# A change to a kernel

A Trainium2 kernel in raw Bass. Each change is traced through the code before it is run; then its result is given, and at the end why.

## The inputs

From the reference program:

~~~python
D_MODEL = 1024
BATCH = 1
SEQ = 128
DEPTH = 2
DEC_BATCH = 1
DEC_SEQ = 256
PAST_LEN = 128
GRID_W = 64
EPS = 1e-6
CONV_CH = 512
CONV_WIDTH = 31
N_Q_HEADS = 8
N_KV_HEADS = 2
Q_PER_KV = N_Q_HEADS // N_KV_HEADS
HEAD_DIM = 128
Q_BLOCK = 128
ROPE_THETA = 10000.0
ATTN_WIDTH = N_Q_HEADS * HEAD_DIM
KV_WIDTH = N_KV_HEADS * HEAD_DIM
IN0_WIDTH = 2 * CONV_CH + ATTN_WIDTH + 2 * KV_WIDTH
OUT0_WIDTH = CONV_CH + ATTN_WIDTH
SPLIT0 = [CONV_CH, 2 * CONV_CH, 2 * CONV_CH + ATTN_WIDTH, 2 * CONV_CH + ATTN_WIDTH + KV_WIDTH]
RET_HEADS = 8
RET_DK = 128
RET_DV = 256
RET_CHUNK = 128
RET_QK_WIDTH = RET_HEADS * RET_DK
RET_V_WIDTH = RET_HEADS * RET_DV
IN1_WIDTH = 2 * RET_QK_WIDTH + 3 * RET_V_WIDTH
SPLIT1 = [RET_QK_WIDTH, 2 * RET_QK_WIDTH, 2 * RET_QK_WIDTH + RET_V_WIDTH, 2 * RET_QK_WIDTH + 2 * RET_V_WIDTH]
N_GROUPS = 4
EXPERTS_PER_GROUP = 4
N_EXPERTS = N_GROUPS * EXPERTS_PER_GROUP
EXPERT_FF = 512
TOP_K = 2
~~~

The reference program's inputs, by name, type and shape:

~~~text
x_prompt: float32 [1, 128, 1024]
x_sample: float32 [1, 256, 1024]
cache_k0: float32 [1, 2, 128, 128]
cache_v0: float32 [1, 2, 128, 128]
state_ret_fwd1: float32 [1, 8, 128, 256]
state_ret_bwd1: float32 [1, 8, 128, 256]
c: float32 [1, 1024]
c_ctx: float32 [1024]
norm_mix_g0: float32 [1024]
mod_w0: float32 [1024, 6144]
mod_b0: float32 [6144]
in_w0: float32 [1024, 2560]
conv_w0: float32 [31, 512]
conv_b0: float32 [512]
conv_norm_g0: float32 [512]
conv_norm_b0: float32 [512]
q_norm_g0: float32 [128]
k_norm_g0: float32 [128]
out_w0: float32 [1536, 1024]
norm_ffn_g0: float32 [1024]
moe_grp_w0: float32 [1024, 4]
moe_grp_b0: float32 [4]
moe_rtr_w0: float32 [4, 1024, 4]
moe_rtr_b0: float32 [4, 4]
moe_w_gate0: float32 [16, 1024, 512]
moe_w_up0: float32 [16, 1024, 512]
moe_w_down0: float32 [16, 512, 1024]
norm_mix_g1: float32 [1024]
mod_w1: float32 [1024, 6144]
mod_b1: float32 [6144]
in_w1: float32 [1024, 8192]
ret_decay_fwd1: float32 [8]
ret_decay_bwd1: float32 [8]
out_w1: float32 [2048, 1024]
norm_ffn_g1: float32 [1024]
moe_grp_w1: float32 [1024, 4]
moe_grp_b1: float32 [4]
moe_rtr_w1: float32 [4, 1024, 4]
moe_rtr_b1: float32 [4, 4]
moe_w_gate1: float32 [16, 1024, 512]
moe_w_up1: float32 [16, 1024, 512]
moe_w_down1: float32 [16, 512, 1024]
final_norm_g: float32 [1024]
~~~

## The kernel

This version passes the check below. Parts that the changes do not touch are left out, as marked.

~~~python
from contextlib import ExitStack
import numpy as np
import concourse.bass as bass
from concourse import mybir
F32 = mybir.dt.float32
I32 = mybir.dt.int32
U32 = mybir.dt.uint32
ALU = mybir.AluOpType
ACT = mybir.ActivationFunctionType
AX = mybir.AxisListType.X
P = 128
D = 1024
KD = D // P
# ... lines 14 to 33 left out
NG, EG, NE = 4, 4, 16
PAIRS = NE // 2
FF = 512
# ... lines 37 to 40 left out
DIRECT = PAIRS - 2
# ... lines 42 to 45 left out
C_ID, C_ONE, C_IOTA, C_UPPER = 0, 128, 256, 320
# ... lines 47 to 97 left out
def moe_slots(order):
    n = len(order)
    return [order[(c if c < LANDING + n else c + 1) % n] for c in range(6 * PAIRS - 1)]
def put_moe(layer):
    places = dict(zip(range(1, 6 * PAIRS), moe_slots(MOE_SLOTS[layer])))
    places[0] = APART
    for c in [*range(1, NSLOT + 1), 0, *range(NSLOT + 1, 6 * PAIRS)]:
# ... lines 105 to 111 left out
    use = [("mod", 0, c) for c in range(MODS)] + [("in", 0, 0), ("in", 0, 1)]
# ... lines 113 to 157 left out
def unit_counts(l, p):
    n, d = OVS * (PAIRS * l + p), OVS * (2 * l + max(p - DIRECT, 0))
    return [n * STEPS[0][i] + d * (STEPS[1][i] - STEPS[0][i]) for i in range(3)] + [n - d, (OVS + 1) * (PAIRS * l + p)]
# ... lines 161 to 179 left out
def backbone_kernel(nc, x_in, cst, par, fgain, cache_k, cache_v, st_in, mod_w, in_w, out_w, w_gate,
                    w_up, w_down, y_out, new_k, new_v, st_out):
    with ExitStack() as ctx:
# ... lines 183 to 186 left out
        PS = ctx.enter_context(nc.psum_tensor("PS", [P, 8, 512], F32))
# ... lines 188 to 191 left out
        C = sb("C", [P, C_ALL])
# ... lines 193 to 197 left out
        counts = sb("counts", [P, PAIRS], I32)
        idx = sb("idx", [P, PAIRS], U32)
        idx2 = sb("idx2", [P, 2, TT], U32)
        brow = sb("brow", [P, PAIRS], I32)
        AREA = LOW + 2 * SLOT
        area = sb("area", [P, AREA])
        ident, ones = C[:, C_ID:C_ID + P], C[:, C_ONE:C_ONE + P]
# ... lines 205 to 229 left out
        h, G, hid, hidT = m(TT, D), m(2, D), m(FF), m(4, P)
        sel, sel_ov = m(TT, P), m(TT, P)
        gd, ge, cd, oh, es, es2, o1, o2, ed = (m(TT, 4) for _ in range(9))
        em, mem, ke = m(TT, 16), m(TT, 16), m(TT, 16)
        row, cntf, pre, brows = m(2, TT), m(PAIRS), m(PAIRS), m(NE)
# ... lines 235 to 237 left out
        diag_f = G.rearrange("p a b -> p (a b)").rearrange("p (c k j) -> p c k j", c=2, k=KD)
        hc = cutter((hT.rearrange("p a b -> p (a b)"), KD * NT))
        gT, gT_ov, y_ov = hc(KD, P), hc(KD, P), hc(D)
        over = y_ov[:, 0:TT * NE * OVS].rearrange("p (a b) -> p a b", b=OVS)
        more = y_ov[:, 512:512 + PAIRS * OVS].rearrange("p (a b) -> p a b", b=OVS)
        tri = y_ov[:, 640:640 + PAIRS * PAIRS].rearrange("p (a b) -> p a b", b=PAIRS)
# ... lines 244 to 247 left out
        y1, y2 = ([[back[l][:, c, :], back[l][:, 2 + c, :], G[:, c, :]] for l in range(2)] for c in range(2))
# ... lines 249 to 303 left out
        sel_ready, idx_mm, idx_ready, h_stored, gath_mm, gath_copied, egate_mm, eup_mm, silu_done, hid_ready = map(sem, (
            "sel_ready", "idx_mm", "idx_ready", "h_stored", "gath_mm", "gath_copied", "egate_mm", "eup_mm", "silu_done",
# ... lines 306 to 312 left out
        yd_filled, combined, selw_ready, selT_mm, selT_copied, y_gated, scat_mm, x_added = map(sem, (
            "yd_filled", "combined", "selw_ready", "selT_mm", "selT_copied", "y_gated", "scat_mm", "x_added"))
# ... lines 315 to 345 left out
        def released(eng, i):
# ... lines 347 to 349 left out
            elif kind == "in":
                eng.wait_ge(proj_mm, JOBS[(l, c, CB - 1 if l == 0 and c < 2 else TT - 1)])
            elif kind == "out" and l == 0:
                s = [1, 2, 0].index(c)
                eng.wait_ge(out_slot if s < 2 else out_mm, s + 1 if s < 2 else 6)
            elif kind == "out":
                eng.wait_ge(out_mm, 6 + OUT_NO[("out", c, 5)])
            else:
                eng.wait_ge(expert_free[c % 6 // 2], PAIRS * l + c // 6 + 1)
        block = ctx.enter_context(nc.Block())
        @block.sync
        def _(sp):
# ... lines 362 to 368 left out
            def kept(l, k):
                if l == 0 and k == 5:
                    sp.wait_ge(out_slot, 2)
                elif l == 0 and k > 5:
# ... lines 373 to 375 left out
                elif l == 1 and k == SUMS:
                    sp.wait_ge(proj_mm, LAST_JOB)
                    sp.wait_ge(sums_done, 6 * len(STEPS1) - 4)
                elif l == 1 and k == 4:
                    sp.wait_ge(mix_ready, 6)
                    sp.wait_ge(rB_mm, TT * 6)
                elif l == 1 and k == 6:
# ... lines 383 to 385 left out
                elif l == 1 and k > 4:
# ... lines 387 to 390 left out
            for i, (kind, l, c) in enumerate(STREAM):
# ... lines 392 to 394 left out
                if kind != "moe":
# ... lines 396 to 398 left out
                    elif kind == "in":
# ... lines 400 to 405 left out
                else:
                    if c == 0:
                        sp.wait_ge(x_ready, TT * (2 * l + 1))
                        for half, dst in enumerate((gate_row, G)):
# ... lines 410 to 416 left out
            sp.wait_ge(expert_free[2], 2 * PAIRS - 1)
# ... lines 418 to 423 left out
        def _(pe):
# ... lines 425 to 456 left out
            def turn_tile(s, t):
                pe.wait_ge(xn_ready, TT * s + t + 1)
                for half in range(2):
                    if t == 2 and s:
                        pe.wait_ge(hT_act if half and s != 2 else hT_dve, TT * s + 2)
                    for i in range(4):
                        k = 4 * half + i
                        mm = pe.transpose(PS[:, turn_bank(s, t, half), i * P:(i + 1) * P], xn[:, t, k * P:(k + 1) * P], ident)
# ... lines 465 to 507 left out
            for n in range(3 * TT):
# ... lines 509 to 514 left out
                for i, hd in enumerate(heads):
                    mm = pe.transpose(PS[:, n % 3, i * P:(i + 1) * P], qk[:, t, hd, :], ident)
                if c == 2 and t == 0:
                    for i in range(KH):
                        mm = pe.transpose(PS[:, n % 3, (KH + i) * P:(KH + i + 1) * P], kc[:, i, :], ident)
# ... lines 520 to 523 left out
            for u in range(TT * QH + 3):
# ... lines 525 to 533 left out
                if 2 <= u < TT * QH + 2:
# ... lines 535 to 537 left out
                    for i in range(1 if w < QH else 3):
                        mm = pe.transpose(PS[:, 5 + w % 2, i * P:(i + 1) * P], pr[:, w % 3, i * P:(i + 1) * P], ident)
# ... lines 540 to 557 left out
            def conv_tokens(t):
                if t == 2:
                    pe.wait_ge(z_ready, 1)
                for b in range(CB):
                    mm = pe.transpose(PS[:, 6 + t % 2, b * P:(b + 1) * P], cv[:, b, TOKCOL[t]:TOKCOL[t] + P], ident)
                mm.then_inc(ln_mm, 1)
            def conv_back(t):
# ... lines 565 to 567 left out
                for b in range(CB):
                    mm = pe.transpose(PS[:, (7, 6, 7)[t], b * P:(b + 1) * P], z[:, t, b * P:(b + 1) * P], ident)
                mm.then_inc(zT_mm, 1)
            def out0(n):
                i = INDEX[("out", 0, (1, 2, 0)[n])]
                arrived(pe, i)
                for t in range(TT):
                    if n == 2:
                        pe.wait_ge(aT_ready, t + 1)
                    for half in range(2):
                        for k in range(4):
                            lhs = aT[:, k, cols(t)] if n == 2 else oT[:, 4 * n + k, cols(t)]
                            mm = pe.matmul(PS[:, 2 * t + half, :], lhs, wslot(i)[:, k, half * 512:half * 512 + 512],
                                           start=n == 0 and k == 0, stop=n == 2 and k == 3)
                        if n == 2:
                            mm.then_inc(out_mm, 1)
                if n < 2:
                    mm.then_inc(out_slot, 1)
            conv_tokens(0)
            conv_tokens(1)
            out0(0)
            conv_tokens(2)
            conv_back(0)
            out0(1)
            conv_back(1)
            conv_back(2)
            out0(2)
            def experts(l):
                s = 2 * l + 1
                norm_turn(s)
                for kk in range(2):
                    for j in range(4):
                        o = V_RW + 160 * l + 20 * (4 * kk + j)
                        mm = pe.matmul(PS[32 * j:32 * j + 32, 1, 0:NT], V[:, o:o + 32], hT[:, 4 * kk + j, :],
                                       start=kk == 0, stop=kk == 1)
                mm.then_inc(router_part, 1)
                pe.wait_ge(router_copied, l + 1)
                for t in range(TT):
                    mm = pe.matmul(PS[:, 2, 20 * t:20 * t + 20], parts[:, t, :], C[:, C_SEL20:C_SEL20 + 20],
                                   start=True, stop=True)
                mm.then_inc(router_mm, 1)
                for t in range(TT):
                    for half in range(2):
                        if t == 2:
                            pe.wait_ge(h_copied, 6 * l + half + 1)
                        for i in range(4):
                            mm = pe.transpose(PS[:, 4 + 2 * (t % 2) + half, i * P:(i + 1) * P],
                                              hT[:, 4 * half + i, cols(t)], ident)
                        mm.then_inc(hback_mm, 1)
                pe.wait_ge(mem_ready, l + 1)
                for t in range(TT):
                    for v in range(t + 1):
                        mm = pe.matmul(PS[:, 3, 16 * t:16 * t + 16], C[:, C_UPPER:C_UPPER + P] if v == t else ones,
                                       mem[:, v, :], start=v == 0, stop=v == t)
                for v in range(TT):
                    mm = pe.matmul(PS[:, 3, 48:64], ones, mem[:, v, :], start=v == 0, stop=v == TT - 1)
                mm.then_inc(rank_mm, 1)
                pe.wait_ge(h_copied, 6 * l + 6)
                base = PAIRS * l
                def here(c):
                    i = INDEX[("moe", l, c)]
                    arrived(pe, i)
                    if PLACE[i] == APART:
                        return [v.rearrange("p a b -> p (a b)")[:, 512 * k:512 * k + 512] for v in (gate_row, G) for k in range(4)]
                    w = wslot(i)
                    return [w[:, k, :] for k in range(4 if c % 6 >= 4 else KD)]
                def token_rows(p):
                    pe.wait_ge(early_ready, 2 * l + p - DIRECT + 1)
                    for t in range(TT):
# ... lines 637 to 649 stand in the diff
                            mm = pe.matmul(PS[64 * e:64 * e + 64, j, :], g[:, k, 64 * e:64 * e + 64],
                                           W[e][k], start=k == 0, stop=k == KD - 1)
                    return mm
                def hid_turn():
                    for i in range(4):
                        mm = pe.transpose(PS[:, 4, i * P:(i + 1) * P], hid[:, i * P:(i + 1) * P], ident)
                    return mm
                def down(half, W):
                    for k in range(4):
                        for e in range(2):
                            mm = pe.matmul(PS[64 * e:64 * e + 64, 5 + half, :], hidT[:, k, 64 * e:64 * e + 64],
                                           W[e][k][:, half * 512:half * 512 + 512], start=k == 0, stop=k == 3)
                    return mm
                def gather(half, pick):
                    for i in range(4):
                        k = 4 * half + i
                        for t in range(TT):
                            mm = pe.matmul(PS[:, 2 + half, i * P:(i + 1) * P], h[:, t, k * P:(k + 1) * P],
                                           pick[:, t, :], start=t == 0, stop=t == TT - 1)
                    return mm
                def turn_picks(pick):
                    for t in range(TT):
                        mm = pe.transpose(PS[:, 7, t * P:(t + 1) * P], pick[:, t, :], ident)
                    return mm
                def scatter(p, n):
                    t, half = BACK[n]
                    return pe.matmul(PS[:, BACK_BANK[p - DIRECT][n], :], selT[:, t, :],
                                     ygate[cnd(t)][:, half * 512:half * 512 + 512], start=True, stop=True)
                def up_few(j, W):
                    for k in range(KD):
                        for half in range(2):
                            for e in range(2):
                                o = 64 * half + OVC * e
                                mm = pe.matmul(PS[o:o + OVC, j, 0:HALF], gT_few[:, k, OVC * e:OVC * e + OVC],
                                               W[e][k][:, half * HALF:half * HALF + HALF], start=k == 0, stop=k == KD - 1)
                    return mm
                def down_few(W):
                    for k in range(4):
                        for half in range(2):
                            for e in range(2):
                                o = 64 * half + OVC * e
                                mm = pe.matmul(PS[o:o + OVC, 5, :], hidT[:, k % 2, 64 * (k // 2) + OVC * e:64 * (k // 2) + OVC * e + OVC],
                                               W[e][k][:, half * 512:half * 512 + 512], start=k == 0, stop=k == 3)
                    return mm
                def unit(p, a, b, c, e, W):
                    pe.wait_ge(ov_picks, e + 1)
                    for k in range(KD):
                        for t in range(TT):
                            mm = pe.matmul(PS[:, 2, k * UROWS:(k + 1) * UROWS], h[:, t, k * P:(k + 1) * P],
                                           sel_ov[:, t, 0:UROWS], start=t == 0, stop=t == TT - 1)
                    mm.then_inc(ov_pe, 1)
                    pe.wait_ge(ov_act, b + 1)
                    if p >= DIRECT:
                        pe.wait_ge(x_added, 6 * (2 * l + p - DIRECT) + 6)
                    up_few(0, W[0:2]).then_inc(ov_pe, 1)
                    up_few(1, W[2:4]).then_inc(ov_pe, 1)
                    if p >= DIRECT:
                        pe.wait_ge(ov_dve, c + 1)
                        turn_picks(sel_ov).then_inc(ov_pe, 1)
                    pe.wait_ge(ov_dve, c + (1 if p < DIRECT else 2))
                    for i in range(2):
                        mm = pe.transpose(PS[:, 4, i * P:(i + 1) * P], hid[:, i * P:(i + 1) * P], ident)
                    mm.then_inc(ov_pe, 1)
                    pe.wait_ge(ov_act, b + 3)
                    down_few(W[4:6]).then_inc(ov_pe, 1)
                    if p >= DIRECT:
                        for t, bank in FEW_BACK:
                            pe.wait_ge(ov_dve, c + (3 if t else 4))
                            for half in range(2):
                                q = slice(64 * half, 64 * half + UROWS)
                                mm = pe.matmul(PS[:, bank + half, :], selT[q, t, :], ygate[cnd(t)][q, 0:512],
                                               start=True, stop=True)
                            if t:
                                mm.then_inc(ov_pe, 1)
                        mm.then_inc(ov_pe, 1)
                def pair(p):
                    g, direct = base + p, p >= DIRECT
                    a, b, c, _, e = unit_counts(l, p)
                    da, db, dc = STEPS[direct]
                    d = 2 * l + p - DIRECT
                    pe.wait_ge(gath_copied, 2 * g + 2)
                    if p == 2:
                        pe.wait_ge(gate_copied, 4 * s + 4)
                    W = [here(6 * p), here(6 * p + 1)]
# ... lines 734 to 745 stand in the diff
                        pe.wait_ge(selw_ready, d + 1)
                        turn_picks(sel).then_inc(selT_mm, 1)
                    if p == 0:
                        pe.wait_ge(counts_ready, l + 1)
# ... lines 750 to 755 stand in the diff
                        gate_rows(s, (0, 1, 2, 3), [0])
                        pe.wait_ge(gath_copied, 2 * g + 4)
                        gate_rows(s, (0, 1, 2, 3), [1])
                    W += [here(6 * p + 4), here(6 * p + 5)]
                    pe.wait_ge(hidT_copied, g + 1)
                    need(pe, y_copied, 2 * (DIRECT * l + min(p, DIRECT)))
                    need(pe, ov_act, b)
                    for half in range(2):
# ... lines 764 to 769 stand in the diff
                            scatter(p, n6).then_inc(scat_mm, 1)
                    with pe.If(n > CAP):
                        if p + 1 < PAIRS:
                            pe.wait_ge(gath_copied, 2 * g + 4)
                        if direct:
                            pe.wait_ge(x_added, 6 * d + 2)
                        else:
                            pe.wait_ge(y_copied, 2 * (DIRECT * l + p) + 2)
                        unit(p, a, b, c, e, W)
                        with pe.If(n < CAP + OVC + 1):
                            pe.wait_ge(ov_pe, a + da)
                            pe.sem_inc(ov_pe, da * (OVS - 1))
                        with pe.Else():
                            with pe.Fori(1, OVS) as u:
                                with pe.If(n > u * OVC + CAP):
                                    unit(p, u * da + a, u * db + b, u * dc + c, u + e, W)
                                with pe.Else():
                                    pe.wait_ge(ov_pe, u * da + a)
                                    pe.sem_inc(ov_pe, da)
                                pe.nop()
                        pe.nop()
                    with pe.Else():
                        need(pe, ov_pe, a)
                        pe.sem_inc(ov_pe, da * OVS)
                    pe.nop()
                pe.wait_ge(sel_ready, DIRECT * l + 1)
                gather(0, sel).then_inc(gath_mm, 1)
                pe.wait_ge(counts_ready, l + 1)
                gather(1, sel).then_inc(gath_mm, 1)
                for p in range(PAIRS):
                    pair(p)
            experts(0)
            turn_tile(2, 0)
            turn_tile(2, 1)
            def out1(j, part, ks):
                i, t, half = INDEX[("out", 1, j)], part // 2, part % 2
                for k in ks:
                    mm = pe.matmul(PS[:, UNTIL[("out", j, part)] % 3, :], mixT[:, k, cols(t)],
                                   wslot(i)[:, k, half * 512:half * 512 + 512], start=k == 0, stop=k == 3)
                return mm
            def bank_free(n):
                if n >= 3:
                    kind, st, t = SHARED[n - 3]
                    if kind == "job":
                        pe.wait_ge(job_copied, COPY_NO[SHARED[n - 3]])
                    elif kind == "out":
                        pe.wait_ge(out_add, OUT_NO[SHARED[n - 3]])
                    elif t == 0:
                        pe.wait_ge(prod_copied, 2 * PAIR_NO[st] + 2)
                    else:
                        pe.wait_ge(sums_done, 6 * PAIR_NO[st] + 3 * t)
            def product(n, j, lhs, rhs):
                for k in range(4):
                    mm = pe.matmul(PS[:, n % 3, j * HALF:(j + 1) * HALF], lhs(k), rhs(k), start=k == 0, stop=k == 3)
                return mm
            for ev in RET:
                kind, a, b = ev
                if ev in UNTIL:
                    n = UNTIL[ev]
                    bank_free(n)
                if kind == "job" and ev not in UNTIL:
                    w, m = wslot(INDEX[("in", 1, a)]), PAIR_NO[a]
                    first, second, third = (UNTIL[("prod", a, i)] for i in range(3))
                    if b == 1:
                        bank_free(first)
                        product(first, 0, lambda k: hT[:, k, cols(1)], lambda k: w[:, k, 0:HALF])
# ... lines 836 to 850 left out
                elif kind == "job":
                    i = INDEX[("in", 1, a)]
                    arrived(pe, i)
                    if a == "q0":
                        if b == 1:
                            turn_tile(2, 2)
                        elif b == 0:
# ... lines 858 to 861 left out
                elif kind == "out":
# ... lines 863 to 865 left out
                elif kind == "half":
# ... lines 867 to 870 left out
                elif kind == "gate":
                    gate_rows(2, [3, 4, 5, 6])
                elif kind == "turn":
# ... lines 874 to 877 left out
                    for t in range(TT):
                        for j, src in enumerate((qtok, ktok)):
                            need(pe, turn_copied, 6 * a + 2 * t + j - 1 if t else 0)
                            for i in range(4):
                                mm = pe.transpose(PS[:, 3 + j, i * P:(i + 1) * P], src[:, t, i * P:(i + 1) * P], ident)
                            mm.then_inc(turn_mm, 1)
                elif kind == "A":
# ... lines 885 to 900 left out
                elif kind == "B":
# ... lines 902 to 918 left out
                elif kind == "C":
# ... lines 920 to 922 left out
                    for t in range(TT):
                        for i in range(2):
                            mm = pe.transpose(PS[:, 6 + t // 2, (t % 2 * 2 + i) * P:(t % 2 * 2 + i + 1) * P],
                                              mix[:, t, i * P:(i + 1) * P], ident)
# ... lines 927 to 930 left out
        def _(act):
            def mod_copies(l, chunks):
                for c in chunks:
                    if c % MODS == MODS - 1:
# ... lines 935 to 937 left out
                        act.activation(modrow[:, g % 2, :], PS[:, mod_bank(g), :], ACT.Copy).then_inc(mod_copied, 1)
# ... lines 939 to 977 left out
            def gate_copies(s, banks, rows=range(4)):
                for i in rows:
                    act.wait_ge(gate_mm, 4 * s + i + 1)
                    act.activation(gate_row[:, i // 2, (i % 2) * 512:(i % 2) * 512 + 512],
                                   PS[:, banks[i % len(banks)], :], ACT.Copy).then_inc(gate_copied, 1)
# ... lines 983 to 999 left out
            for n in range(3 * TT):
# ... lines 1001 to 1010 left out
                if c == 2:
                    act.activation(vv[:, (0, 2, 3)[t], :, :].rearrange("p a b -> p (a b)"), PS[:, n % 3, KH * HD:512], ACT.Copy)
# ... lines 1013 to 1016 left out
                for i, hd in enumerate(heads):
                    a = act.activation(qk[:, t, hd, :], PS[:, n % 3, i * HD:(i + 1) * HD], ACT.Copy,
                                       scale=stat[:, r + i:r + i + 1])
                a.then_inc(qk_copied, 1)
                for _, l, c in MODS_BEHIND[n]:
                    mod_copies(l, [c])
            gate_copies(0, (3, 4), range(2, 4))
            for i in range(KH):
                act.wait_ge(qk_copied, 3 * TT)
                act.dma_start(new_v[i], vv[:, 0, i, :]).then_inc(kv_out, 16)
                act.wait_ge(qk_ready, 2 * TT + 1)
                act.dma_start(new_k[i], qk[:, 0, QH + i, :]).then_inc(kv_out, 16)
            for n in range(3 * TT):
                c, t = n // TT, n % TT
                act.wait_ge(qkT_mm, n + 1)
                if c < 2:
                    a = act.activation(qT[:, 4 * c:4 * c + 4, cols(t)], PS[:, n % 3, :].rearrange("p (a b) -> p a b", a=4),
                                       ACT.Copy)
                else:
                    a = act.activation(kT[:, :, (0, 2, 3)[t], :],
                                       PS[:, n % 3, 0:KH * P].rearrange("p (a b) -> p a b", a=KH), ACT.Copy)
                    if t == 0:
                        a = act.activation(kT[:, :, 1, :], PS[:, n % 3, KH * P:2 * KH * P].rearrange("p (a b) -> p a b", a=KH),
                                           ACT.Copy)
                a.then_inc(qkT_copied, 1)
            preload(ACT.Exp)
            for u in range(TT * QH + 3):
                if u < TT * QH:
                    n = P if u < QH else 3 * P
                    act.wait_ge(s_max, u + 1)
                    need(act, prT_mm, u - 2)
                    act.activation(pr[:, u % 3, 0:n], PS[:, 3 + u % 2, 0:n], ACT.Exp, bias=stat[:, 46 + u % 2:47 + u % 2],
                                   scale=HD ** -0.5, accum_out=stat[:, 48 + u % 2:49 + u % 2]).then_inc(exp_done, 1)
                    if u % 3 == 0:
                        mod_copies(1, [MODS + u // 3])
                if 2 <= u < TT * QH + 2:
                    w = u - 2
                    n = P if w < QH else 3 * P
                    act.wait_ge(prT_mm, w + 1)
                    act.activation(prT[:, w % 2, 0:n], PS[:, 5 + w % 2, 0:n], ACT.Copy).then_inc(prT_copied, 1)
                if u >= 3 and (u - 3) % 4 == 3:
                    g = (u - 3) // 4
                    act.wait_ge(o_mm, g + 1)
                    act.activation(oT[:, 4 * (g % 2):4 * (g % 2) + 4, cols(g // 2)],
                                   PS[:, 7, :].rearrange("p (a b) -> p a b", a=4),
                                   ACT.Copy).then_inc(o_copied, 1)
            for t in range(TT):
                act.wait_ge(ln_var, t + 1)
                act.activation(stat[:, 58 + t % 2:59 + t % 2], stat[:, 57:58], ACT.Sqrt, bias=eps).then_inc(ln_std, 1)
            for t in range(TT):
                act.wait_ge(zT_mm, t + 1)
                for b in range(CB):
                    a = act.activation(aT[:, b, cols(t)], PS[:, (7, 6, 7)[t], b * P:(b + 1) * P], ACT.Silu,
                                       bias=V[:, V_CNB + b:V_CNB + b + 1], scale=V[:, V_CNG + b:V_CNG + b + 1])
                a.then_inc(aT_ready, 1)
            def experts(l):
                s = 2 * l + 1
                norm(s)
                act.wait_ge(router_part, l + 1)
                act.activation(parts.rearrange("p a b -> p (a b)"), PS[:, 1, 0:NT], ACT.Copy).then_inc(router_copied, 1)
                for i in range(6):
                    act.wait_ge(hback_mm, 6 * l + i + 1)
                    act.activation(h[:, i // 2, (i % 2) * 512:(i % 2) * 512 + 512], PS[:, 4 + i % 4, :],
                                   ACT.Copy).then_inc(h_copied, 1)
                act.wait_ge(route_d, 2 * l + 1)
                act.activation(ge, gd, ACT.Exp).then_inc(route_e, 1)
                act.wait_ge(route_d, 2 * l + 2)
                act.activation(rs[:, 6, :], rs[:, 5, :], ACT.Exp).then_inc(route_e, 1)
                base = PAIRS * l
                def copy2(dst, bank):
# ... lines 1087 to 1097 stand in the diff
                    act.wait_ge(ov_pe, a + 1)
                    act.activation(gT_few.rearrange("p a b -> p (a b)"), PS[:, 2, :], ACT.Copy).then_inc(ov_act, 1)
                    act.wait_ge(ov_pe, a + 2)
                    act.activation(sgate[:, 0:HALF], PS[:, 0, 0:HALF], ACT.Silu).then_inc(ov_act, 1)
                    with act.If(n < bound):
                        act.sem_inc(expert_free[0], 1)
                        act.wait_ge(ov_pe, a + 3)
                        act.sem_inc(expert_free[1], 1)
                    act.wait_ge(ov_pe, a + 4)
                    if p >= DIRECT:
                        act.activation(selT.rearrange("p a b -> p (a b)"), PS[:, 7, 0:NT], ACT.Copy)
                        act.wait_ge(ov_pe, a + 5)
                    act.activation(hidT[:, 0:2, :].rearrange("p a b -> p (a b)"), PS[:, 4, 0:HALF], ACT.Copy).then_inc(ov_act, 1)
                    if p < DIRECT:
                        act.wait_ge(ov_pe, a + 5)
                        act.wait_ge(ov_stored, stored)
                        act.activation(y_ov[:, 0:512], PS[:, 5, :], ACT.Copy).then_inc(ov_act, 1)
                        act.wait_ge(ov_act, b + 4)
                        for half in range(2):
                            act.dma_start(yd[bass.ds(at, UROWS), half * 512:half * 512 + 512],
                                          y_ov[64 * half:64 * half + UROWS, 0:512]).then_inc(ov_stored, 16)
                    else:
                        act.wait_ge(ov_pe, a + 6)
                        act.sem_inc(ov_act, 1)
                def scale_back(t):
                    act.wait_ge(y1_back[t], 16 * (l + 1))
                    act.activation(y1[l][t], y1[l][t], ACT.Identity, scale=there[:, 0, t:t + 1]).then_inc(y1_scaled, 1)
                def pair(p):
                    g, direct = base + p, p >= DIRECT
                    a, b, c, o, _ = unit_counts(l, p)
                    da, db, dc = STEPS[direct]
                    d = 2 * l + p - DIRECT
                    n = act.value_load(counts[0:1, p:p + 1], min_val=0, max_val=NT)
                    if p == PAIRS - 1:
                        for t in range(TT):
                            scale_back(t)
                    act.wait_ge(egate_mm, g + 1)
                    act.activation(sgate, PS[:, 0, :], ACT.Silu).then_inc(silu_done, 1)
                    with act.If(n < CAP + 1):
                        act.sem_inc(expert_free[0], 1)
# ... lines 1138 to 1149 stand in the diff
                    if direct:
                        act.wait_ge(down_mm, 2 * g + 2)
                    else:
                        need(act, pair_stored, 16 * (DIRECT * l + p))
                        for half in range(2):
                            act.wait_ge(down_mm, 2 * g + half + 1)
                            act.activation(ysb[:, half * 512:half * 512 + 512], PS[:, 5 + half, :],
                                           ACT.Copy).then_inc(y_copied, 1)
                        act.wait_ge(y_copied, 2 * (DIRECT * l + p) + 2)
                        if p == 0:
                            act.wait_ge(rows_ready, l + 1)
                        at = act.value_load(brow[0:1, p:p + 1], min_val=0, max_val=YROWS - P)
                        act.wait_ge(ov_stored, 32 * o + 16)
                        store(ysb, at, pair_stored)
                    with act.If(n > CAP):
                        unit(p, a, b, at + P, 32 * o + 16, n, CAP + OVC + 1)
                        with act.If(n < CAP + OVC + 1):
                            act.wait_ge(ov_act, b + db)
                            act.sem_inc(ov_act, db * (OVS - 1))
                            if not direct:
                                act.wait_ge(ov_stored, 32 * o + 48)
                                act.sem_inc(ov_stored, 32 * (OVS - 1))
                        with act.Else():
                            with act.Fori(1, OVS) as u:
                                with act.If(n > u * OVC + CAP):
                                    unit(p, u * da + a, u * db + b, at + u * UROWS + P, u * 32 + 32 * o + 16, n,
                                         u * OVC + CAP + OVC + 1)
                                with act.Else():
                                    act.wait_ge(ov_act, u * db + b)
                                    act.sem_inc(ov_act, db)
                                    if not direct:
                                        act.wait_ge(ov_stored, u * 32 + 32 * o + 16)
                                        act.sem_inc(ov_stored, 32)
                                act.nop()
                        act.sem_inc(expert_free[2], 1)
                    with act.Else():
                        act.sem_inc(expert_free[2], 1)
                        need(act, ov_act, b)
                        act.sem_inc(ov_act, db * OVS)
                        if not direct:
# ... lines 1190 to 1196 stand in the diff
            experts(0)
            norm(2)
            def load_state(a):
                for d in range(2):
                    act.dma_start(st0[:, a % 2, d, :], st_in[d][a]).then_inc(st_loaded[a % 2], 16)
            def copy_products(a):
                n, part = PAIR_NO[a], int(a[1])
                if a[0] == "q":
                    need(act, mix_ready, 4 * part)
                elif a[0] == "k":
                    need(act, kd_ready, 4 * part)
                elif a[0] == "v":
                    need(act, rB_mm, TT * 2 * (part - 1))
                else:
                    need(act, mix_ready, 2 * (part - 1))
                act.wait_ge(prod_mm, 2 * n + 1)
                need(act, sums_done, 6 * n - 4)
                act.activation(products, PS[:, UNTIL[("prod", a, 0)] % 3, :], ACT.Copy).then_inc(prod_copied, 1)
                act.wait_ge(proj_mm, JOBS[(1, a, 1)])
                act.activation(target(a)[:, 1024 + HALF:1536], PS[:, UNTIL[("prod", a, 0)] % 3, 0:HALF],
                               ACT.Copy).then_inc(prod_copied, 1)
            load_state(0)
            load_state(1)
            act.activation(dec[:, 4, :], V[:, V_DEC:V_DEC + 16], ACT.Exp).then_inc(dec_ready, 1)
            act.wait_ge(dec_ready, 2)
            lgam = dec[:, 4, :]
            for d in range(2):
                for h0, pc in ((0, (0, 1)[d]), (1, (2, 3)[d])):
                    act.activation(dec[:, h0, d * RH:(d + 1) * RH], lgam[:, d * RH:(d + 1) * RH], ACT.Exp,
                                   scale=C[:, C_POS + pc:C_POS + pc + 1])
            act.activation(dec[:, 2, :], lgam, ACT.Exp, scale=float(P)).then_inc(dec_ready, 1)
            for a in range(RH):
                for d in range(2):
                    o = (C_DF, C_DB)[d]
                    i = act.activation(masks[:, a, d, :], C[:, o:o + P], ACT.Exp, scale=lgam[:, d * RH + a:d * RH + a + 1])
                i.then_inc(mask_exp, 1)
            spare = k1T.rearrange("p a b -> p (a b)")[:, 0:TT * DV].rearrange("p (a b) -> p a b", a=TT)
            for ev in RET:
                kind, a, b = ev
                if kind == "job" and a in PAIR_NO and b == 1:
                    copy_products(a)
                elif kind == "job" and ev in COPY_NO and ev not in UNTIL:
                    g = sg1[int(a[1]) % 2][:, "fb".index(a[0]), 1:TT, :]
                    act.wait_ge(sums_done, 6 * PAIR_NO[a] + 6)
                    act.activation(g, g, ACT.Silu).then_inc(job_copied, 1)
                elif kind == "job" and ev in COPY_NO:
                    act.wait_ge(proj_mm, JOBS[(1, a, b)])
                    bank, part = UNTIL[ev] % 3, int(a[1])
                    if a == "f1" and b == 0:
                        act.wait_ge(gate_mm, 12)
                    if a[0] == "q":
                        need(act, mix_ready, 4 * part)
                        if part == 0:
                            act.wait_ge(gate_copied, 8)
                    dst = {"q": qtok, "k": ktok, "v": v1[part % 2]}.get(a[0])
                    if a[0] in "fb":
                        dst = sg1[part % 2][:, "fb".index(a[0]), :, :]
                        need(act, mix_ready, 2 * (part - 1))
                    if a[0] == "v":
                        need(act, rB_mm, TT * 2 * (part - 1))
                    if a[0] == "k":
                        need(act, kd_ready, 4 * part)
                    act.activation(dst[:, b, :], PS[:, bank, :],
                                   ACT.Silu if a[0] in "fb" else ACT.Copy).then_inc(job_copied, 1)
                elif kind == "gate":
                    gate_copies(2, [3, 4, 5, 6])
                elif kind == "turn":
                    for t in range(TT):
                        for j, dst in enumerate((q1T, k1T)):
                            act.wait_ge(turn_mm, 6 * a + 2 * t + j + 1)
                            act.activation(dst[:, :, cols(t)], PS[:, 3 + j, :].rearrange("p (a b) -> p a b", a=4),
                                           ACT.Copy, scale=DK ** -0.5 if j else 1.0).then_inc(turn_copied, 1)
                elif kind == "A":
                    act.wait_ge(rA_mm, 3 * a + 2)
                    need(act, state_out, 32 * a)
                    act.activation(stout.rearrange("p a b -> p (a b)"), PS[:, 4, :], ACT.Copy).then_inc(stout_ready, 1)
# ... lines 1273 to 1275 left out
                elif kind == "B":
# ... lines 1277 to 1287 left out
                elif kind == "C":
# ... lines 1289 to 1292 left out
                    for t in range(2):
                        i = act.activation(mixT[:, o:o + 2, cols(t)],
                                           PS[:, 6, t * 2 * P:(t + 1) * 2 * P].rearrange("p (a b) -> p a b", a=2), ACT.Copy)
                    i.then_inc(mixT_copied, 1)
                    act.wait_ge(mixT_mm, 2 * a + 2)
                    act.activation(mixT[:, o:o + 2, cols(2)], PS[:, 7, 0:2 * P].rearrange("p (a b) -> p a b", a=2),
                                   ACT.Copy).then_inc(mixT_copied, 1)
# ... lines 1300 to 1308 left out
        def _(pool):
# ... lines 1310 to 1323 left out
            def experts(l):
                base = PAIRS * l
# ... lines 1326 to 1330 left out
                for p in range(DIRECT, PAIRS):
                    pool.wait_ge(idx_ready, 2 * l + p - DIRECT + 1)
                    pool.indirect_dma_start(G[:, p - DIRECT, :], None, hd[l], bass.IndirectOffsetOnAxis(idx[:, p:p + 1], 0)
# ... lines 1334 to 1338 left out
                pool.wait_ge(expert_free[2], base + DIRECT)
                for t in range(TT):
                    if t == 2:
                        pool.wait_ge(gath_mm, 2 * (base + PAIRS))
# ... lines 1343 to 1366 left out
        def _(dve):
# ... lines 1368 to 1427 left out
            def gate_diag(s, chunks=range(2)):
                l, piece = s // 2, 16 + 24 * (s % 2)
                for c in chunks:
                    dve.tensor_tensor(diags[s][:, c, :, :], ident.unsqueeze(1).to_broadcast([P, KD, P]),
# ... lines 1432 to 1547 left out
            def experts(l):
# ... lines 1549 to 1590 left out
                base = PAIRS * l
# ... lines 1592 to 1617 left out
                picks(0, sel).then_inc(sel_ready, 1)
# ... lines 1619 to 1623 left out
                link(dve.tensor_tensor(more, cntf.unsqueeze(2).to_broadcast([P, PAIRS, OVS]),
                                       steps.unsqueeze(1).to_broadcast([P, PAIRS, OVS]), ALU.is_gt))
                link(dve.tensor_reduce(pre, more, AX, ALU.add))
                link(dve.tensor_tensor(tri, pre.unsqueeze(1).to_broadcast([P, PAIRS, PAIRS]),
                                       C[:, C_TRI:C_TRI + PAIRS * PAIRS].rearrange("p (a b) -> p a b", a=PAIRS), ALU.mult))
                link(dve.tensor_reduce(pre, tri, AX, ALU.add))
                link(dve.scalar_tensor_tensor(brows.rearrange("p (a b) -> p a b", b=2),
                                              pre.unsqueeze(2).to_broadcast([P, PAIRS, 2]), float(UROWS),
# ... lines 1632 to 1637 left out
                link(dve.tensor_tensor(over2, over2, land.unsqueeze(1).to_broadcast([P, TT * PAIRS, 2, OVS]), ALU.mult))
# ... lines 1639 to 1669 left out
                def pair(p):
                    g, direct, last = base + p, p >= DIRECT, p == PAIRS - 1
# ... lines 1672 to 1675 left out
                    if DIRECT <= p + 3 < PAIRS:
                        picks(p + 3, sel_ov).then_inc(early_ready, 1)
                    if p + 1 <= DIRECT:
                        dve.wait_ge(gath_mm, 2 * g + 2)
                        if p + 1 < DIRECT:
                            picks(p + 1, sel).then_inc(sel_ready, 1)
                        else:
                            link(picks(p + 1, sel))
                            weighted(p + 1, sel).then_inc(selw_ready, 1)
                    elif last:
                        dve.wait_ge(selT_mm, d)
                        link(picks(p, sel))
                        weighted(p, sel).then_inc(selw_ready, 1)
                        for t in range(TT):
                            back_to_x(t)
                    if p == 1:
                        dve.wait_ge(expert_free[0], base + 1)
# ... lines 1693 to 1696 left out
                    if DIRECT <= p + 3 < PAIRS:
# ... lines 1698 to 1777 left out
                for p in range(PAIRS):
# ... lines 1779 to 1843 left out
            for ev in order:
# ... lines 1845 to 1851 left out
                elif kind == "job" and b and a[0] in "qk":
                    dve.wait_ge(job_copied, COPY_NO[ev])
                    roped(ev)
                elif kind == "out":
# ... lines 1856 to 1873 left out
                elif kind == "A":
# ... lines 1875 to 1887 left out
                elif kind == "B":
# ... lines 1889 to 1902 left out
                elif kind == "C":
# ... lines 1904 to 1917 left out
def shape_constants():
# ... lines 1919 to 1955 left out
    c[:, C_TRI:C_TRI + PAIRS * PAIRS] = np.tril(np.ones((PAIRS, PAIRS)), -1).reshape(-1)
# ... lines 1957 to 1982 left out
        return nc.dram_tensor(name, shape, _mybir.dt.from_np(_np.dtype("float32")), kind="ExternalOutput").ap()
# ... lines 1984 to 2002 left out
~~~

## The check

Each version is built for the chip and then run in the instruction-level simulator with its race detector on. The run must end, and the outputs must be finite and agree with the reference within bounds. A version can fail by a data race, a semaphore race, a deadlock, NaN or inf, wrong values, a read of memory that it has not written, or a refusal by the build. The simulator fills memory that was never written with NaN and refuses most reads of bytes that still belong to an earlier tile. The race detector takes semaphore waits and drains, with what follows from them, as order. Queue order serves between TensorE's matmuls and transposes, except in the row-tile case below; on another engine it does not order a compute instruction's write after an earlier compute instruction's read, whatever the distance. It also counts as data races, when nothing orders them, two engines on one PSUM bank and 32-partition quadrant, reads included; two matmuls from different row tiles of one tiling mode into one bank and quadrant; and two Pool instructions in which different Q7 cores both read or both write the same 16 partitions, the cores being counted from each operand's start partition. A wait on an engine's compute instruction covers its earlier compute instructions. Most reads of SBUF or PSUM bytes last written under another tensor's name are refused, padding included.

## Change 1, to the kernel above

~~~diff
--- before.py
+++ after.py
@@ -637,13 +637,19 @@
                         mm = pe.matmul(PS[:, 7, p:p + 1], sel_ov[:, t, :], C[:, C_TOK + t:C_TOK + t + 1],
                                        start=t == 0, stop=t == TT - 1)
                     mm.then_inc(idx_mm, 1)
-                def turn_tokens(p):
+                def turn_tokens(p, half):
                     pe.wait_ge(g_loaded[p - DIRECT], 16 * (l + 1))
-                    for half in range(2):
-                        for i in range(4):
-                            k = 4 * half + i
-                            mm = pe.transpose(PS[:, 2 + half, i * P:(i + 1) * P], G[:, p - DIRECT, k * P:(k + 1) * P], ident)
-                        mm.then_inc(gath_mm, 1)
+                    for i in range(4):
+                        k = 4 * half + i
+                        mm = pe.transpose(PS[:, 2 + half, i * P:(i + 1) * P], G[:, p - DIRECT, k * P:(k + 1) * P], ident)
+                    mm.then_inc(gath_mm, 1)
+                def next_tokens(p, half):
+                    if p + 1 < DIRECT:
+                        if half == 0:
+                            pe.wait_ge(sel_ready, DIRECT * l + p + 2)
+                        gather(half, sel).then_inc(gath_mm, 1)
+                    elif p + 1 < PAIRS:
+                        turn_tokens(p + 1, half)
                 def up(j, g, W):
                     for k in range(KD):
                         for e in range(2):
@@ -734,12 +740,7 @@
                     up(0, gT, W).then_inc(egate_mm, 1)
                     W += [here(6 * p + 2), here(6 * p + 3)]
                     up(1, gT, W[2:4]).then_inc(eup_mm, 1)
-                    if p + 1 < DIRECT:
-                        pe.wait_ge(sel_ready, DIRECT * l + p + 2)
-                        gather(0, sel).then_inc(gath_mm, 1)
-                        gather(1, sel).then_inc(gath_mm, 1)
-                    elif p + 1 < PAIRS:
-                        turn_tokens(p + 1)
+                    next_tokens(p, 0)
                     if direct:
                         need(pe, x_added, 6 * d)
                         need(pe, ov_dve, c)
@@ -750,6 +751,7 @@
                     n = pe.value_load(counts[0:1, p:p + 1], min_val=0, max_val=NT)
                     pe.wait_ge(hid_ready, g + 1)
                     hid_turn().then_inc(hidT_mm, 1)
+                    next_tokens(p, 1)
                     if DIRECT <= p + 3 < PAIRS:
                         token_rows(p + 3)
                     if p == 1:
@@ -764,6 +766,8 @@
                         down(half, W[4:6]).then_inc(down_mm, 1)
                     if direct:
                         pe.wait_ge(selT_copied, d + 1)
+                        if p == DIRECT:
+                            pe.wait_ge(gath_copied, 2 * g + 4)
                         for n6 in range(2 * TT):
                             if n6 < 3 or n6 == 4:
                                 pe.wait_ge(y_gated, 4 * d + (1, 2, 3, 0, 4)[n6])
@@ -1087,11 +1091,10 @@
                     for half in range(2):
                         a = act.activation(dst[:, half * 512:half * 512 + 512], PS[:, bank + half, :], ACT.Copy)
                     return a
-                def gathered(p):
-                    for half in range(2):
-                        act.wait_ge(gath_mm, 2 * (base + p) + half + 1)
-                        act.activation(gT[:, 4 * half:4 * half + 4, :].rearrange("p a b -> p (a b)"), PS[:, 2 + half, :],
-                                       ACT.Copy).then_inc(gath_copied, 1)
+                def gathered(p, half):
+                    act.wait_ge(gath_mm, 2 * (base + p) + half + 1)
+                    act.activation(gT[:, 4 * half:4 * half + 4, :].rearrange("p a b -> p (a b)"), PS[:, 2 + half, :],
+                                   ACT.Copy).then_inc(gath_copied, 1)
                 def store(src, at, landed):
                     act.dma_start(yd[bass.ds(at, P), :], src).then_inc(landed, 16)
                 def unit(p, a, b, at, stored, n, bound):
@@ -1138,12 +1141,14 @@
                         act.wait_ge(eup_mm, g + 1)
                         act.sem_inc(expert_free[1], 1)
                     if p + 1 < PAIRS:
-                        gathered(p + 1)
+                        gathered(p + 1, 0)
                     if direct:
                         act.wait_ge(selT_mm, d + 1)
                         act.activation(selT.rearrange("p a b -> p (a b)"), PS[:, 7, 0:NT], ACT.Copy).then_inc(selT_copied, 1)
                     act.wait_ge(hidT_mm, g + 1)
                     act.activation(hidT.rearrange("p a b -> p (a b)"), PS[:, 4, :], ACT.Copy).then_inc(hidT_copied, 1)
+                    if p + 1 < PAIRS:
+                        gathered(p + 1, 1)
                     if p == 1:
                         gate_copies(s, (0, 1, 2, 3))
                     at = 0
@@ -1190,7 +1195,8 @@
                             act.wait_ge(ov_stored, 32 * o + 16)
                             act.sem_inc(ov_stored, 32 * OVS)
                     act.nop()
-                gathered(0)
+                for half in range(2):
+                    gathered(0, half)
                 act.wait_ge(counts_ready, l + 1)
                 for p in range(PAIRS):
                     pair(p)
~~~

### Trace

1. The diff, in its order.
   - PE `turn_tokens(p, half)` does one half: bank 2 or 3, four transposes of `G`, one `gath_mm`. The new `next_tokens(p, half)` picks `gather` or `turn_tokens`.
   - PE `pair`: half 0 of pair p+1 stays after `up(1, ...)`.
   - PE `pair`: half 1 moves behind `hid_turn()` (bank 4).
   - PE `pair`: new wait `gath_copied >= 2g+4` before the scatters, only for p == DIRECT.
   - ACT `gathered(p, half)` does one half: bank 2+half into half of `gT`.
   - ACT `pair`: half 0 stays before the `selT` copy, half 1 comes after the `hidT` copy and before `gate_copies`.
   - ACT prologue: `gathered(0, half)` for both halves.

2. Counts. PAIRS = 8 and DIRECT = 6. The prologue gives `gath_mm` 1 and 2 for l = 0. Pair 0 gives 3 (half 0) and 4 (half 1), pair 3 gives 9 and 10, pair 6 gives 15 and 16, pair 7 none. ACT waits for `2 * (base + p) + half + 1`: in pair 0, `gathered(1, 0)` waits for 3 and `gathered(1, 1)` for 4. In pair 6 the waits are 15 and 16. For l = 1 base = 8, so the prologue waits for 17 and 18. Totals are unchanged, and each semaphore still has one incrementing engine, in order.

3. Can PE and ACT now block each other? PE order in a pair is half 0, `turn_picks(sel)` if direct, `hid_turn`, half 1. ACT order is half 0, the `selT` copy behind `selT_mm`, the `hidT` copy behind `hidT_mm`, half 1. These agree. PE later waits for `hidT_copied >= g+1`, which ACT gives before it asks for half 1. The next pair starts with `gath_copied >= 2(g+1)+2`, and ACT reaches that after `hidT`. No cycle here.

4. Does DVE need half 1 before it gives `hid_ready`? In pair p, if `p + 1 <= DIRECT`, it waits for `gath_mm >= 2g+2`, both halves of pair p itself. For p = 0 this is 2, from the prologue; for p = 3 it is 8, given by pair 2 after that pair's `hid_turn`. PE's half 1 in pair 2 needs `hid_ready` of pair 2, which belongs to DVE's previous pair. `sel_ready` for p+1 is given right after the DVE wait. PE asks for it at half 0 with value `DIRECT * l + p + 2`: 2 at p = 0, 6 at p = 4. The printed waits form no loop; the left-out DVE lines 1698 to 1777 show nothing either way.

5. Is `sel` overwritten under the later half 1? In pair 2 `gather(1, sel)` for pair 3 reads it. DVE writes `picks(4, sel)` in its pair 3 after `gath_mm >= 8`, which is precisely that gather's increment. The last such gather is for pair 5, issued in pair 4 and giving 12; DVE at p = 5 waits for 12 before `picks(6, sel)`. At p = 7 it waits for `selT_mm`, after the pair 6 transpose of `sel`. Closed.

6. `G`: at p = 5 `turn_tokens(6, 0)` and `(6, 1)` both wait for `g_loaded[0] >= 16(l+1)`, the second redundantly. At p = 6 the same holds for `g_loaded[1]`. Pool reuses `G` at t == 2 only behind `gath_mm >= 2 * (base + PAIRS)`, which is 16: the last half 1 of pair 6. Thus both halves have been read. The diagonal also lies in `G` (`diag_f`). Its matmuls at p = 1 precede `token_rows(6)` at p = 3, on whose chain through `idx_mm` Pool's load waits with `idx_ready`.

7. Bank 2 before half 0: ACT's read of the previous contents is covered by the pair's opening wait `gath_copied >= 2g+2`. Bank 3 before half 1 has the same cover, being later in PE's order. At p = 2 the gate rows may have used banks 2 and 3; PE waits for `gate_copied >= 4s+4` at the top of pair 2, before both writes. An overflow unit's bank 2 is read for `gT_few` before `ov_act >= b+1`, which PE awaits inside the unit.

8. Gate rows at p = 1: chunk 0 goes out first, then `pe.wait_ge(gath_copied, 2 * g + 4)`, then chunk 1. ACT gives 2g+4 from `gathered(2, 1)`, before `gate_copies(s, (0, 1, 2, 3))`, so the wait does not depend on a gate copy. Banks 2 and 3 have been read by then. Banks 0 and 1 precede that wait, but SiLU has read bank 0 and PE has passed `hid_ready` for bank 1, as before.

9. `gT`: could ACT overwrite half 1 while `up(1, gT, ...)` reads it? The copy waits for the `gath_mm` of a matmul issued after that `up` on TensorE. The Trainium skill's TensorE page says matmuls start and complete in program order, so the increment covers the reads. The next `up(0)` waits for both copies. Closed for half 0 too.

10. Scatters: what did `selT_copied` formerly imply? ACT copied both banks before `selT`, so it covered banks 2 and 3. Now half 1 follows `hidT`, and `selT_copied` or `hidT_copied` covers bank 2 alone. If `BACK_BANK[0]` holds bank 3, pair 6's scatter could strike ACT's read. The new wait at p == DIRECT asks for 2·6+4 = 16 (32 for l = 1), exactly the copy of pair 7's half 1. At p = 7 nothing is gathered, and its opening wait already asks for 16. DVE's reads follow `scat_mm`, hence also follow that copy.

11. Other users of the lost implication: `down` writes banks 5 and 6 and reads `hidT`, behind `hidT_copied`. `unit` writes bank 2 behind `gath_copied >= 2g+4` when p+1 < PAIRS. Its bank 4 transposes follow `hidT_copied`. `token_rows` writes bank 7, read by neither moved copy. Bank 4 against bank 3: PE writes bank 3 while ACT copies bank 4, different banks, so the collision rule of the Trainium skill's PSUM page is not touched.

12. `hid_turn` now precedes half 1, so `hidT_mm` no longer covers it, but the ACT copy of half 1 has its own wait. No new operand, shape or space appears. The riskiest new access is pair 6's scatter into a bank that ACT may still be copying for pair 7; `if p == DIRECT: pe.wait_ge(gath_copied, 2 * g + 4)` closes it. The forecast is a pass, with a small remainder for the left-out DVE lines.

Verdict before the run: it passes the check (chance of passing: 93 in 100).

### Result

The version passed the check. It also gave the right result on a Trainium2 chip.

## Why change 1 passed

A near version failed with a data race:

~~~text
PsumBankConflict: PSUM bank conflict (core 0): PE WRITE(PS) and the earlier Activation READ(PS) both use PSUM bank 3, partitions 0-31, and nothing orders them: the earlier instruction is Activation instruction #270 and engine PE is only synchronized with Activation instructions through #269.
Prior Instruction I-10090 : ACT Activation wait:S[gath_mm]>=16 out=[dt.float32@hT_set+512:[[3072, 128], [1, 512]]] in=[dt.float32@PS_set+1536:[[4096, 128], [1, 512]], 0, 1, 0] func=ActivationFunctionType.Copy  update:S[gath_copied]++1
[cut]
~~~

From that version to this one:

~~~diff
--- before.py
+++ after.py
@@ -767,4 +767,6 @@
                     if direct:
                         pe.wait_ge(selT_copied, d + 1)
+                        if p == DIRECT:
+                            pe.wait_ge(gath_copied, 2 * g + 4)
                         for n6 in range(2 * TT):
                             if n6 < 3 or n6 == 4:
~~~

The weakest place is pair 6, the first direct pair, where PE's scatters write PSUM while ACT may still be copying bank 3 for pair 7. Before the change ACT copied both gathered halves ahead of `selT`, so `pe.wait_ge(selT_copied, d + 1)` covered banks 2 and 3. Now `gathered(p + 1, 1)` stands after the `hidT` copy, and neither `selT_copied` nor `hidT_copied` covers it. The added `pe.wait_ge(gath_copied, 2 * g + 4)` asks for 16 at p = 6, l = 0, which is exactly that copy's increment.

The near version lacks only this wait and its `if`. Its message names the ACT copy with `wait:S[gath_mm]>=16`, reading `PS_set+1536`. 1536 / 512 = 3, so this is bank 3, half 1 of pair 7. PE was ordered only through #269, likely the `hidT` copy. The PE write is likely a scatter; `BACK_BANK` is not printed.

The deciding rule is in the check's text and in the message: two engines on one bank and quadrant need an order. The Trainium skill's PSUM page likewise reports an error and wrong data for such a collision on trn2. The near version on a chip: not run. Pair 7 gathers nothing further, and its opening wait is already 2·7 + 2 = 16.

The trace in hindsight. The forecast was right. Step 10 decided it: it saw that `selT_copied` had lost its cover of bank 3 and found 16 (32 for l = 1) as the value that restores it, the same copy that the near version's message names. Step 4 leaves the DVE lines open, step 8 assumes which banks `gate_rows` uses, and steps 7 and 10 lean on unprinted bank tables and DVE reads. The pass settles these doubts for the simulator's checks on the paths that this run took, and the near run confirms that a PE write reaches bank 3 in that window.

To carry over. When a PSUM copy is moved behind another copy on the same engine, look for later accesses by other engines to its bank, reads included, that relied on the other copy's semaphore, and check that waits or drains still order them after the moved copy, for example a wait on its own count or on that of a later compute instruction on its engine.
